# A change to a kernel

A Trainium2 kernel in raw Bass. Each change is traced through the code before it is run; then its result is given, and at the end why.

## The inputs

From the reference program:

~~~python
D_MODEL = 2048
BATCH = 1
SEQ = 256
DEPTH = 2
DIFF_HEADS = 8
DIFF_QK_DIM = 64
DIFF_V_DIM = 128
DIFF_WIDTH = DIFF_HEADS * DIFF_V_DIM
MLA_HEADS = 8
MLA_Q_RANK = 512
MLA_KV_RANK = 512
MLA_NOPE_DIM = 128
MLA_ROPE_DIM = 64
MLA_V_DIM = 128
MLA_WIDTH = MLA_HEADS * MLA_V_DIM
MIX_WIDTH = DIFF_WIDTH + MLA_WIDTH
IN_SIZES = (
    DIFF_HEADS * 2 * DIFF_QK_DIM,
    DIFF_HEADS * 2 * DIFF_QK_DIM,
    DIFF_WIDTH,
    DIFF_WIDTH,
    MLA_Q_RANK,
    MLA_KV_RANK,
    MLA_ROPE_DIM,
    MLA_WIDTH,
)
IN_WIDTH = sum(IN_SIZES)
ROPE_THETA = 10000.0
NUM_BUCKETS = 32
MAX_DISTANCE = 128
BLOCK_Q = 128
EPS = 1e-6
NEG_INF = -1e30
DEPTH_2 = 1
SSM_HEAD_DIM = 64
SSM_HEADS = D_MODEL // SSM_HEAD_DIM
D_SSM = SSM_HEADS * SSM_HEAD_DIM
SSM_GROUPS = 8
HEADS_PER_GROUP = SSM_HEADS // SSM_GROUPS
D_STATE = 128
CONV_WIDTH = 4
SSD_CHUNK = 128
D_XBC = D_SSM + 2 * SSM_GROUPS * D_STATE
ATT_HEAD_DIM = 128
ATT_HEADS = D_MODEL // ATT_HEAD_DIM
D_ATT = ATT_HEADS * ATT_HEAD_DIM
def setup_inputs(seed=0):
    out = dict(first_inputs(seed))
    for name, value in second_inputs(seed + 1).items():
        if name != "x":
            out[name + "_2"] = value
    return out
def setup_inputs(seed=0):
    import zlib
    import numpy as np
    out = dict(_drawn_inputs(seed))
    spreads = {}
    factors = {'diff_subln_g': 5.012, 'mla_q_norm_g': 8.0, 'mla_kv_norm_g': 8.0, 'conv_b_2': 5.491}
    for name, (base, spread) in spreads.items():
        noise = np.random.default_rng([zlib.crc32(name.encode()), seed]).standard_normal(out[name].shape)
        drawn = base * np.exp(spread * noise) if base else spread * noise
        out[name] = __import__('jax').numpy.asarray(drawn.astype(out[name].dtype))
    for name, factor in factors.items():
        out[name] = (out[name] * factor).astype(out[name].dtype)
    return out
~~~

## The kernel

This version passes the check below. Parts that the changes do not touch are left out, as marked.

~~~python
import math
from contextlib import ExitStack, contextmanager
import concourse.bass as bass
from concourse import mybir
F32 = mybir.dt.float32
F32R = mybir.dt.float32r
ALU = mybir.AluOpType
ACT = mybir.ActivationFunctionType
ET = mybir.EngineType
AX = mybir.AxisListType
P = 128
D = 2048
S = 256
T = S // P
DEPTH = 2
UNIT = 512
KC = 2
CHUNK = KC * UNIT
RING = 4
KT = D // P
UC = KT // KC
EPS = 1e-6
NEG = -1e30
CREDIT = 512
DH, DQK, DV = 8, 64, 128
MH, NOPE, ROPE, MV = 8, 128, 64, 128
QR = KVR = 512
W_IN = 6208
SH, SG, HPG, SN = 32, 8, 4, 128
# ... lines 30 to 38 left out
C_G, C_QG, C_KVG, C_SUB, C_LAM, C_INIT = 0, 16, 20, 24, 152, 408
C_N = 410
B_PRE, B_MLP, B_SSM, B_CW, B_CB, B_DTB, B_AL, B_DS = 0, 16, 32, 48, 176, 208, 240, 272
B_N = 304
class Mark:
    def __init__(self, sem, n, frames):
        self.sem, self.n, self.frames = sem, n, frames
class Marks:
    def __init__(self, nc, plan):
        self.nc, self.plan, self.stack = nc, plan, []
        self.count, self.named = {}, {}
        self.eng = {"pe": nc.tensor, "act": nc.scalar, "dve": nc.vector, "pool": nc.gpsimd,
                    "sp": nc.sync}
        self.handle = {}
    def add(self, name, handle, start=0):
        self.handle[name], self.count[name] = handle, start
# ... lines 55 to 57 left out
    def loop(self, name, n, carry=()):
        for eng, names in carry:
            for m in names:
                if m in self.named:
                    self.wait(eng, self.named[m])
        start = dict(self.count)
        with self.nc.Fori(0, n, engines=(ET.PE, ET.Activation, ET.DVE, ET.Pool)) as i:
            frame = {"name": name, "var": i, "n": n, "live": True, "marks": {}}
            self.stack.append(frame)
            yield i
            self.stack.pop()
            frame["live"] = False
        for s in self.count:
            self.plan[(name, s)] = self.count[s] - start[s]
            self.count[s] = start[s] + n * (self.count[s] - start[s])
        for k, m in frame["marks"].items():
            self.plan[(name, "last", k)] = (m.sem, m.n)
    def done(self, ins, sem, name=None, by=1):
        ins.then_inc(self.handle[sem], by)
        self.count[sem] += by
        return self.keep(name, Mark(sem, self.count[sem], list(self.stack)))
# ... lines 79 to 97 left out
    def wait_value(self, eng, sem, v, alone=True):
        self.eng[eng].wait_ge(self.handle[sem], v)
        if alone and not isinstance(v, int):
            self.eng[eng].sem_inc(self.handle["holder_" + eng])
    def wait(self, eng, m):
        if m is not None:
            self.wait_value(eng, m.sem, self.value(m.sem, m.n, m.frames))
    def wait_last(self, eng, name):
        if not self.stack:
            return self.wait(eng, self.named.get(name))
        f = self.stack[-1]
        if name in f["marks"]:
            return self.wait(eng, f["marks"][name])
        last = self.plan.get((f["name"], "last", name))
        if last is None:
            return self.wait(eng, self.named.get(name))
        sem, n = last
        self.wait_value(eng, sem, self.value(sem, n, list(self.stack), back=f))
def build(nc, plan, x, layer_c, w_in, w_uq, w_ukv, w_out, rel_table, block_c, rows_c, w_in_2,
          w_out_2, w_up, w_down, c_ident, c_tri, c_mask, c_bucket, c_rope, out):
    with ExitStack() as ctx:
        def sb(name, shape, dt=F32):
            return ctx.enter_context(nc.sbuf_tensor(name, shape, dt))
        def sem(name):
            return ctx.enter_context(nc.semaphore(name))
        M = Marks(nc, plan)
        pe, act, dve, pool, sp = nc.tensor, nc.scalar, nc.vector, nc.gpsimd, nc.sync
        wait, done, last, keep = M.wait, M.done, M.wait_last, M.keep
# ... lines 126 to 128 left out
        a_hi = sb("a_hi", [P, KT, S], F32R)
        a_lo = sb("a_lo", [P, KT, S], F32R)
        b_hi = sb("b_hi", [P, 2 * GT, S], F32R)
        b_lo = sb("b_lo", [P, 2 * GT, S], F32R)
        xres = sb("xres", [P, T, D])
        ident = sb("ident", [P, P])
        tri = sb("tri", [P, P])
        ones = sb("ones", [P, P])
        masks = sb("masks", [P, 2, S])
        cvals = sb("cvals", [P, 2])
        lc = sb("lc", [P, C_N])
        bc = sb("bc", [P, B_N])
        ARENA = 21 * 1024
        arena = sb("arena", [P, ARENA])
        stat = sb("stat", [P, 128])
        def cut(at, *shape):
            n = 1
            for v in shape:
                n *= v
            assert at + n <= ARENA, (at, n)
            ap = arena[:, at:at + n]
            if len(shape) == 2:
                return ap.rearrange("p (a b) -> p a b", b=shape[1])
            if len(shape) == 3:
                return ap.rearrange("p (a b c) -> p a b c", b=shape[1], c=shape[2])
            return ap
        pg = ctx.enter_context(nc.psum_tensor("pg", [P, 2, 2, 512], F32))
        pa = ctx.enter_context(nc.psum_tensor("pa", [P, 4, 512], F32))
        bias_dram = nc.dram_tensor("bias_scratch", (P, DH, 512), F32, kind="Internal").ap()
        for e in ("pe", "act", "dve", "pool"):
            M.add(e, sem(f"progress_{e}"), CREDIT)
            M.eng[e].sem_inc(M.handle[e], CREDIT)
        for e in ("pe", "act", "dve", "pool", "sp"):
            M.handle["holder_" + e] = sem(f"holder_{e}")
        landed = [sem(f"landed{s}") for s in range(RING)]
        M.add("rounded", sem("rounded"))
        M.add("split", sem("split"), RING)
        dve.sem_inc(M.handle["split"], RING)
        M.add("used", sem("used"))
        M.count["unit"] = 0
        M.add("out_a", sem("out_a"), 2)
# ... lines 170 to 176 stand in the diff
            return M.value(name, M.count[name], M.stack)
        def stream():
            c = [0]
            def load(src, n, k, base):
                s = c[0] % RING
                num = base + c[0]
                M.wait_value("sp", "split", num + 1)
                dst = raw[:, s, 0:k * n].rearrange("p (k n) -> p k n", k=k)
                sp.dma_start(dst, src.rearrange("(k p) n -> p k n", p=P)).then_inc(landed[s], 32)
                c[0] += 1
            def units(w, col, n, base, chunks=UC):
                c0 = c[0]
                with sp.Fori(0, n) as u:
                    for j in range(chunks):
                        load(w[j * KC * P:(j + 1) * KC * P, bass.ds(u * UNIT + col, UNIT)], UNIT, KC,
                             base + u * chunks)
                assert chunks % RING == 0
                c[0] = c0 + n * chunks
            with sp.Fori(0, DEPTH) as l:
# ... lines 196 to 205 left out
                def low_rank(w, c0, cn, h0, hn):
                    for j in range(2):
                        s = c[0] % RING
                        M.wait_value("sp", "split", lb + c[0] + 1)
                        for k in range(KC):
                            dst = raw[:, s, k * UNIT:(k + 1) * UNIT].rearrange("p (h c) -> p h c", h=hn)
                            r0 = (j * KC + k) * P
                            sp.dma_start(dst, w[r0:r0 + P, h0:h0 + hn, c0:c0 + cn]).then_inc(
# ... lines 214 to 222 left out
                for half in range(2):
                    units(w_out[bass.ds(l * D + half * (D // 2), D // 2), :], 0, 4, lb, UC // 2)
# ... lines 225 to 232 stand in the diff
                for j in range(UC):
                    load(w_up[j * KC * P:(j + 1) * KC * P, bass.ds(g, UNIT)], UNIT, KC, base)
# ... lines 235 to 254 left out
            for j in range(RING):
                s = (c[0] + j) % RING
                M.wait_value("sp", "split", c[0] + j + 1)
                sp.dma_start(raw[:, s, :].rearrange("p (k n) -> p k n", k=KC),
                             w_down[0:KC * P, 0:UNIT].rearrange("(k p) n -> p k n", p=P)).then_inc(
# ... lines 260 to 263 left out
        def split_next():
            s = M.count["rounded"] % RING
            M.count[f"landed{s}"] += 32
            M.wait_value("act", f"landed{s}", here(f"landed{s}"), alone=False)
            if chunk_no[0]:
                M.wait_value("act", "used", here("used"), alone=False)
            done(act.copy(w_hi[:, s, :], raw[:, s, :]), "rounded")
            M.wait_value("dve", "rounded", here("rounded"), alone=False)
            done(dve.tensor_tensor(w_lo[:, s, :], raw[:, s, :], w_hi[:, s, :].bitcast(F32),
                                   ALU.subtract), "split")
        hosted = {"at": 0, "steps": {}}
        def host(steps):
            hosted["at"], hosted["steps"] = 0, steps
            for f in steps.get(-1, ()):
                f()
        def multiply(emit):
            s = M.count["used"] % RING
            M.wait_value("pe", "split", here("used") + RING + 1, alone=False)
# ... lines 282 to 300 left out
        def row_chunk(s, k0, par, first, final, a0, act_hi=None, act_lo=None, n=UNIT, kc=KC):
# ... lines 302 to 312 left out
        def unit(kind, evac, chunks=UC, a0=0, n=UNIT, kc=KC, hi=None, lo=None, after=None):
            par = M.count["unit"] % 2
            M.wait_value("pe", "out_a", here("unit") + 1)
            M.wait_value("pe", "out_v", here("unit") + 1)
# ... lines 317 to 331 left out
        def copy_rows(dst):
            def evac(par):
                return (act.copy(dst(0), pg[:, par, 0, :]), dve.tensor_copy(dst(1), pg[:, par, 1, :]))
            return evac
        def copy_cols(dst):
            def evac(par):
                return (act.copy(dst(0), pg[:, par, 0, :].rearrange("p (f s) -> p f s", f=2)),
                        dve.tensor_copy(dst(1), pg[:, par, 1, :].rearrange("p (f s) -> p f s", f=2)))
            return evac
        def fence(engines=("pe", "act", "dve", "pool"), on=("pe", "act", "dve", "pool"), gemm=True):
# ... lines 342 to 398 stand in the diff
            n = 2 * maps
            mx, neg, den, rec = (stat[:, base + n * i:base + n * (i + 1)] for i in range(4))
# ... lines 401 to 450 left out
            def move_step():
                wait("pe", box["finished"])
                for t in range(T):
                    ins = pe.transpose(pa[:, 3, S + t * P:S + (t + 1) * P], turned[:, t, :], ident[:, :])
# ... lines 455 to 461 left out
        def schedule(heads, at):
            steps = {-1: [heads[0][0]]}
            for i, (h, when) in enumerate(zip(heads, at)):
                for rank, slot in enumerate(when, 1):
                    fs = steps.setdefault(slot, [])
                    fs.append(h[rank])
                    if rank == 1 and i + 1 < len(heads):
                        fs.append(heads[i + 1][0])
# ... lines 470 to 517 stand in the diff
        krT = cut(13 * 1024, S)
        kr = cut(13 * 1024 + 256, T, ROPE)
        krd = cut(13 * 1024 + 512, T, 2 * ROPE)
        tmp = cut(8 * 1024, T, D)
        rt = cut(14 * 1024, T, 1152)
        q_s, k_s, b_st = (cut(16640 + S * i, S) for i in range(3))
        sc = [cut(17408, 2, 3 * P), cut(14 * 1024, 2, 3 * P)]
        w_s = cut(18176, 3 * P)
        pt_s = cut(18560, 3 * P)
# ... lines 527 to 536 stand in the diff
                m = done(dve.tensor_tensor_reduce(lamt[:, i, :], lc[:, C_LAM + 128 * i:C_LAM + 128 * i + 64],
                                                  lc[:, C_LAM + 128 * i + 64:C_LAM + 128 * i + 128], 1.0,
# ... lines 539 to 541 left out
            wait("dve", m)
            m = done(dve.tensor_tensor(stat[:, 62:63], stat[:, 61:62], stat[:, 60:61], ALU.subtract), "dve")
# ... lines 544 to 562 stand in the diff
            for t in range(T):
                za = tok[:, t, 1024:2048].rearrange("p (h v) -> p h v", h=DH)
# ... lines 565 to 568 left out
            def diff_head(h, e):
# ... lines 570 to 573 left out
                def score():
                    for mm in range(2):
                        r = slice(mm * DQK, (mm + 1) * DQK)
                        pe.matmul(pa[:, mm, 0:P], q_s[r, 0:P], k_s[r, 0:P], start=True, stop=True)
                        ins = pe.matmul(pa[:, mm, P:3 * P], q_s[r, P:S], k_s[r, 0:S], start=True,
# ... lines 579 to 613 left out
            with M.loop("c_zb", 2) as u:
                host(schedule([diff_head(u * 4 + e, e) for e in range(4)],
                              [(0, 3, 4, 6), (4, 7, 8, 10), (7, 10, 11, 13), (11, 14, 15, 15)]))
                for e in range(2):
                    unit("row", copy_rows(lambda t: tok[:, t, bass.ds(u * (2 * UNIT) + (2048 + e * UNIT),
# ... lines 619 to 637 stand in the diff
                half = ROPE // 2
                for src, dst, heads in ((tok[:, t, 2048:2560], rt[:, t, 0:512], MH),
# ... lines 640 to 651 left out
                    wait("dve", m)
                    m = done(dve.tensor_tensor(d3, d3, rot, ALU.add), "dve", "rope_add")
# ... lines 654 to 676 stand in the diff
                    if e % 2 == 0:
                        done(pool.tensor_copy(b_st, flat(qrT[:, bass.ds(hp * 2 + e // 2, 1), :])), "pool")
                    return done(pool.tensor_copy(q_s, flat(qkT[:, bass.ds(hp * 4 + e, 1), :])), "pool")
                def score():
                    k_h = flat(qkT[:, bass.ds(hp * 4 + (MH + e), 1), :])
                    for (a, b, _), qc, nk in zip(ROWS, (slice(0, P), slice(P, S)), (P, S)):
                        pe.matmul(pa[:, 0, a:b], q_s[:, qc], k_h[:, 0:nk], start=True, stop=False)
                        ins = pe.matmul(pa[:, 0, a:b], b_st[r, qc], krT[r, 0:nk], start=False, stop=True)
# ... lines 685 to 698 left out
            def add_x(u, e):
                def evac(par):
                    xs = [xres[:, t, bass.ds(u * (2 * UNIT) + e * UNIT, UNIT)] for t in range(T)]
# ... lines 702 to 708 stand in the diff
                for e in range(2):
                    unit("row", add_x(u, e), chunks=UC // 2, hi=b_hi, lo=b_lo)
            host({})
            fence(("pe",), gemm=False)
# ... lines 713 to 741 stand in the diff
        sc[0], sc[1] = cut(17408, 1, 3 * P), cut(17408 + 384, 1, 3 * P)
# ... lines 743 to 765 left out
        host({})
# ... lines 767 to 804 stand in the diff
        dtf = dt.rearrange("p t h -> p (t h)")
        dA = cut(A + 4 * n2, T, SH)
        acs = cut(A + 5 * n2, 3, SH)
        aneg = cut(A + 7 * n2, SH)
        def chain(ins):
            m = done(ins, "dve")
            wait("dve", m)
            return m
# ... lines 813 to 829 left out
        chain(dve.tensor_scalar(dtf, dtf, 0.0, None, ALU.max))
# ... lines 831 to 861 stand in the diff
        ac_s = cut(G + 656, 3, HPG)
# ... lines 863 to 866 left out
        mix = cut(4 * 1024, T, D)
# ... lines 868 to 944 left out
        def put(dst, u, e, add):
            def evac(par):
                d = [dst[:, t, bass.ds(u * (2 * UNIT) + e * UNIT, UNIT)] for t in range(T)]
                if not add:
                    return act.copy(d[0], pg[:, par, 0, :]), dve.tensor_copy(d[1], pg[:, par, 1, :])
                done(dve.tensor_tensor(d[0], d[0], pg[:, par, 0, :], ALU.add), "dve")
                return act.nop(), dve.tensor_tensor(d[1], d[1], pg[:, par, 1, :], ALU.add)
            return evac
        fence()
        with M.loop("out_att", 2) as u:
# ... lines 955 to 957 left out
            for e in range(2):
# ... lines 959 to 985 stand in the diff
                for i in range(2):
                    r = h_t[:, b, i, :]
                    last("act", f"hidden{b}")
                    m = done(act.activation(r, pg[:, par, i, :], ACT.Relu), "act")
                    wait("act", m)
                    m = done(act.activation(r, r, ACT.Square), "act")
                    wait("act", m)
                    r3 = r.rearrange("p (f s) -> p f s", f=2)
                    hh = b_hi[:, 4 * b + 2 * i:4 * b + 2 * i + 2, :]
                    hl = b_lo[:, 4 * b + 2 * i:4 * b + 2 * i + 2, :]
                    a = act.copy(hh, r3)
                    m = done(a, "act")
                    wait("dve", m)
                    m = done(dve.tensor_tensor(hl, r3, hh.bitcast(F32), ALU.subtract), "dve")
                keep(f"hidden{b}", m)
                return act.nop(), dve.nop()
            unit("col", evac)
        def down(b, name):
            last("pe", f"hidden{b}")
            with M.loop(name, 2) as u:
                for e in range(2):
# ... lines 1007 to 1012 stand in the diff
                up(1 - b)
                down(b, f"down{b}")
        fence(("pe",), gemm=False)
        up(1)
# ... lines 1017 to 1026 stand in the diff
    inv = (1.0 / (10000.0 ** (np.arange(0, ROPE, 2, dtype=np.float32) / ROPE))).astype(np.float32)
    ang = (pos[:, None] * inv[None, :]).astype(np.float32)
# ... lines 1029 to 1050 left out
    return np.stack([causal, dil], axis=1).astype(np.float32)
def kernel(**inputs):
# ... lines 1053 to 1056 left out
    def cols(v):
        return v.reshape(-1, P).T
# ... lines 1059 to 1065 stand in the diff
            rows(g["diff_subln_g"][l]), rows(g["diff_lambda"][l]),
            rows(np.array([li, 1.0 - li], np.float32))], axis=1))
    conv = g["conv_w_2"][0].reshape(4, 32, P).transpose(2, 1, 0).reshape(P, 128)
    block_c = np.concatenate([
# ... lines 1070 to 1095 left out
~~~

## The check

Each version is built for the chip and then run in the instruction-level simulator with its race detector on. The run must end, and the outputs must be finite and agree with the reference within bounds. A version can fail by a data race, a semaphore race, a deadlock, NaN or inf, wrong values, a read of memory that it has not written, or a refusal by the build. The simulator fills memory that was never written with NaN and refuses most reads of bytes that still belong to an earlier tile.

## Change 1, to the kernel above

~~~diff
--- before.py
+++ after.py
@@ -170,7 +170,7 @@
         M.add("out_v", sem("out_v"), 2)
         act.sem_inc(M.handle["out_a"], 2)
         dve.sem_inc(M.handle["out_v"], 2)
-        for n in ("ld_const", "ld_layer", "ld_bias"):
+        for n in ("ld_x", "ld_table", "ld_const", "ld_layer", "ld_bias"):
             M.add(n, sem(n))
         stored = sem("stored")
         def here(name):
@@ -225,8 +225,9 @@
                 assert c[0] == LAYER_CHUNKS, c[0]
             c[0] = DEPTH * LAYER_CHUNKS
             units(w_in_2[:, :], D + XBC + SH, 12, 0)
-            units(w_in_2[:, :], 0, 12, 0)
+            units(w_in_2[:, :], 0, 4, 0)
             load(w_in_2[:, D + XBC:D + XBC + SH], SH, KT, 0)
+            units(w_in_2[:, :], D, 8, 0)
             units(w_out_2[D:2 * D, :], 0, 4, 0)
             units(w_out_2[0:D, :], 0, 4, 0)
             def up(g, base):
@@ -342,57 +343,77 @@
             for e in engines:
                 for o in on + (("used", "out_a", "out_v") if gemm else ()):
                     M.wait_value(e, o, here(o))
-        def all_wait():
-            fence()
         def rstd(ss, dst, width):
             n = ss.shape[1]
             m = done(dve.tensor_scalar(ss, ss, 1.0 / width, EPS, ALU.mult, ALU.add), "dve")
             wait("pool", m)
             return done(pool.tensor_tensor(dst, ss, cvals[:, 1:2].to_broadcast([P, n]), ALU.pow), "pool")
-        def transpose_split(src, ntiles, a0, gain=None, ready=None):
-            for kp in range(ntiles // 2):
-                b = kp % 2
-                if ready:
-                    wait("pe", ready)
-                last("pe", f"xp_lo{b}")
+        def transposer(src, a0, gain=None, diag=None, banks=(0, 1, 2, 3), free=None):
+            def turn(kp):
+                b = banks[kp % len(banks)]
+                last("pe", f"bank{b}")
                 for kk in range(2):
                     for t in range(T):
                         k = 2 * kp + kk
-                        ins = pe.transpose(pa[:, b, kk * S + t * P:kk * S + (t + 1) * P],
-                                           src(t)[:, k * P:(k + 1) * P], ident[:, :])
+                        o = pa[:, b, kk * S + t * P:kk * S + (t + 1) * P]
+                        if diag is None:
+                            ins = pe.transpose(o, src(t)[:, k * P:(k + 1) * P], ident[:, :])
+                        else:
+                            ins = pe.matmul(o, src(t)[:, k * P:(k + 1) * P], diag(t), start=True,
+                                            stop=True)
                 m = done(ins, "pe")
                 wait("act", m)
                 wait("dve", m)
+                if free:
+                    free(kp)
                 if gain is None:
                     dst_h = a_hi[:, a0 + 2 * kp:a0 + 2 * kp + 2, :]
                     dst_l = a_lo[:, a0 + 2 * kp:a0 + 2 * kp + 2, :]
                     ps = pa[:, b, :].rearrange("p (k s) -> p k s", k=2)
                     h = done(act.copy(dst_h, ps), "act")
                     wait("dve", h)
-                    done(dve.tensor_tensor(dst_l, ps, dst_h.bitcast(F32), ALU.subtract), "dve",
-                         f"xp_lo{b}")
+                    return done(dve.tensor_tensor(dst_l, ps, dst_h.bitcast(F32), ALU.subtract), "dve",
+                                f"bank{b}")
+                for kk in range(2):
+                    k = 2 * kp + kk
+                    h = done(act.activation(a_hi[:, a0 + k, :], pa[:, b, kk * S:(kk + 1) * S], ACT.Copy,
+                                            scale=gain[:, k:k + 1]), "act")
+                wait("dve", h)
+                for kk in range(2):
+                    k = 2 * kp + kk
+                    m = done(dve.scalar_tensor_tensor(a_lo[:, a0 + k, :], pa[:, b, kk * S:(kk + 1) * S],
+                                                      gain[:, k:k + 1], a_hi[:, a0 + k, :].bitcast(F32),
+                                                      ALU.mult, ALU.subtract), "dve", f"bank{b}")
+                return m
+            return turn
+        def feed(turn, n, ahead=3):
+            marks = {}
+            def bring(kp):
+                marks[kp] = turn(kp)
+            steps = {k: [] for k in range(-1, n)}
+            for kp in range(n):
+                steps[max(kp - ahead, -1)].append(lambda kp=kp: bring(kp))
+            for kp in range(n):
+                steps[kp - 1].append(lambda kp=kp: wait("pe", marks[kp]))
+            return steps
+        def square_sums(srcs, tmps, ss):
+            for i, (src, tmp) in enumerate(zip(srcs, tmps)):
+                if i % 2 == 0:
+                    a = done(act.activation(tmp, src, ACT.Square, accum_out=ss[:, i:i + 1]), "act")
                 else:
-                    for kk in range(2):
-                        k = 2 * kp + kk
-                        h = done(act.activation(a_hi[:, a0 + k, :], pa[:, b, kk * S:(kk + 1) * S], ACT.Copy,
-                                                scale=gain[:, k:k + 1]), "act")
-                    wait("dve", h)
-                    for kk in range(2):
-                        k = 2 * kp + kk
-                        done(dve.scalar_tensor_tensor(a_lo[:, a0 + k, :], pa[:, b, kk * S:(kk + 1) * S],
-                                                      gain[:, k:k + 1], a_hi[:, a0 + k, :].bitcast(F32),
-                                                      ALU.mult, ALU.subtract), "dve", f"xp_lo{b}")
-        def norm(src, width, tmp, st):
-            for t in range(T):
-                m = done(act.activation(tmp(t), src(t), ACT.Square, accum_out=stat[:, st + t:st + t + 1]),
-                         "act")
-            wait("dve", m)
-            r = rstd(stat[:, st:st + T], stat[:, st + 2:st + 2 + T], width)
-            wait("dve", r)
-            for t in range(T):
-                m = done(dve.tensor_scalar(tmp(t), src(t), stat[:, st + 2 + t:st + 3 + t], None, ALU.mult),
+                    v = done(dve.tensor_tensor_reduce(tmp, src, src, 1.0, 0.0, ALU.mult, ALU.add,
+                                                      ss[:, i:i + 1]), "dve")
+            return a, v
+        def norm_diag(srcs, tmps, width):
+            n = len(srcs)
+            ss, rs = stat[:, 32:32 + n], stat[:, 40:40 + n]
+            for m in square_sums(srcs, tmps, ss):
+                wait("dve", m)
+            wait("dve", rstd(ss, rs, width))
+            for i in range(n):
+                m = done(dve.tensor_scalar(diags[:, i, :], ident[:, :], rs[:, i:i + 1], None, ALU.mult),
                          "dve")
-            return m
+            wait("pe", m)
         ROWS = ((0, P, P), (P, 3 * P, 0))
         def head(e, stage, score, maps, mask, scale, weights, pt, v, finish, turned=None, dest=None):
             base = 64 + 32 * e
@@ -470,48 +491,51 @@
             return steps
         def flat(ap):
             return ap.rearrange("p a s -> p (a s)")
-        sp.dma_start(xres[:, :, :], x.rearrange("(t p) d -> p t d", p=P)).then_inc(M.handle["ld_const"], 16)
-        for dst, src in ((ident[:, :], c_ident), (tri[:, :], c_tri), (masks[:, :, :], c_mask)):
-            sp.dma_start(dst, src).then_inc(M.handle["ld_const"], 16)
-        sp.dma_start(bc[:, :], block_c).then_inc(M.handle["ld_const"], 16)
         bucket = cut(0, 512)
         table = cut(512, DH)
-        rope = sb("rope", [P, T, 2, ROPE])
-        sp.dma_start(bucket[0:33, :], c_bucket).then_inc(M.handle["ld_const"], 16)
-        sp.dma_start(table[0:32, :], rel_table).then_inc(M.handle["ld_const"], 16)
-        sp.dma_start(rope[:, :, :, :], c_rope).then_inc(M.handle["ld_const"], 16)
-        M.count["ld_const"] = 8 * 16
-        stream()
-        done(dve.memset(ones[:, :], 1.0), "dve")
-        done(dve.memset(cvals[:, 0:1], EPS), "dve")
-        done(dve.memset(cvals[:, 1:2], -0.5), "dve")
-        m_tab = done(dve.memset(table[32:33, :], 1.0), "dve")
-        for e in ("pe", "act", "dve", "pool"):
-            M.eng[e].wait_ge(M.handle["ld_const"], M.count["ld_const"])
-            wait(e, m_tab)
-        for _ in range(RING):
-            split_next()
         bias = cut(19456, DH, S)
         vec = cut(1024, DH, 512)
-        vmarks = {}
-        for h in range(DH):
-            if h >= 2:
-                wait("pe", vmarks[h - 2])
-            m = done(pe.matmul(pa[:, h % 2, :], table[0:33, h:h + 1].to_broadcast([33, P]),
-                               bucket[0:33, :], start=True, stop=True), "pe")
-            wait("act", m)
-            vmarks[h] = done(act.copy(vec[:, h, :], pa[:, h % 2, :]), "act")
-        wait("pool", vmarks[DH - 1])
-        pool.dma_start(bias_dram, vec[:, :, :]).then_inc(M.handle["ld_bias"], 16)
-        M.wait_value("pool", "ld_bias", 16)
+        diags = cut(18176, 4, P)
+        rope = sb("rope", [P, T, 2, ROPE])
         vecs = bias_dram.rearrange("p h j -> (p h j)")
         skew = bass.AP(tensor=vecs.tensor, offset=vecs.offset + P - 1,
                        ap=[[DH * 512 - 1, P], [512, DH], [1, S]])
-        pool.dma_start(bias[:, :, :], skew).then_inc(M.handle["ld_bias"], 16)
+        for dst, src in ((bucket[0:33, :], c_bucket), (table[0:32, :], rel_table)):
+            act.dma_start(dst, src).then_inc(M.handle["ld_table"], 16)
+        M.count["ld_table"] = 2 * 16
+        sp.dma_start(ident[:, :], c_ident).then_inc(M.handle["ld_x"], 16)
+        for t in range(T):
+            sp.dma_start(xres[:, t, :], x[t * P:(t + 1) * P, :]).then_inc(M.handle["ld_x"], 16)
+        M.count["ld_x"] = 3 * 16
+        for dst, src in ((tri[:, :], c_tri), (masks[:, :, :], c_mask), (bc[:, :], block_c),
+                         (rope[:, :, :, :], c_rope)):
+            act.dma_start(dst, src).then_inc(M.handle["ld_const"], 16)
+        M.count["ld_const"] = 4 * 16
+        done(dve.memset(cvals[:, 1:2], -0.5), "dve")
+        m_tab = done(dve.memset(table[32:33, :], 1.0), "dve")
+        done(dve.memset(ones[:, :], 1.0), "dve")
+        M.wait_value("pe", "ld_table", M.count["ld_table"])
+        wait("pe", m_tab)
+        vmarks = {}
+        for h in range(DH):
+            if h >= 4:
+                wait("pe", vmarks[h - 4])
+            m = done(pe.matmul(pa[:, h % 4, :], table[0:33, h:h + 1].to_broadcast([33, P]),
+                               bucket[0:33, :], start=True, stop=True), "pe")
+            e, fn = (("act", act.copy), ("dve", dve.tensor_copy))[h % 2]
+            wait(e, m)
+            vmarks[h] = done(fn(vec[:, h, :], pa[:, h % 4, :]), e)
+        for h in (DH - 2, DH - 1):
+            wait("sp", vmarks[h])
+        sp.dma_start(bias_dram, vec[:, :, :]).then_inc(M.handle["ld_bias"], 16)
+        M.wait_value("sp", "ld_bias", 16)
+        sp.dma_start(bias[:, :, :], skew).then_inc(M.handle["ld_bias"], 16)
         M.count["ld_bias"] = 32
-        for e in ("pe", "act", "dve", "pool"):
-            M.eng[e].wait_ge(M.handle["ld_bias"], 32)
-        all_wait()
+        stream()
+        for e in ("pe", "act", "dve"):
+            M.wait_value(e, "ld_x", M.count["ld_x"])
+        for e in ("act", "dve"):
+            wait(e, m)
         tok = cut(0, T, 8 * UNIT)
         qkT = cut(8 * 1024, 16, S)
         qrT = cut(12 * 1024, 4, S)
@@ -527,10 +551,15 @@
         og = cut(18944, T, P)
         junk = cut(19200, P)
         lamt = cut(19200, 2, 64)
-        with M.loop("layer", DEPTH) as l:
-            all_wait()
+        def next_layer(l):
+            M.wait_value("pool", "dve", here("dve"))
             pool.dma_start(lc[:, :], layer_c[bass.ds(l * P, P), :]).then_inc(M.handle["ld_layer"], 16)
             M.count["ld_layer"] += 16
+            norm_diag([xres[:, t, :] for t in range(T)], [tmp[:, t, :] for t in range(T)], D)
+        next_layer(0)
+        for _ in range(RING):
+            split_next()
+        with M.loop("layer", DEPTH) as l:
             for e in ("act", "dve"):
                 M.wait_value(e, "ld_layer", here("ld_layer"))
             for i in range(2):
@@ -544,19 +573,21 @@
             wait("dve", m)
             done(dve.tensor_tensor(stat[:, 62:63], stat[:, 62:63], lc[:, C_INIT:C_INIT + 1],
                                    ALU.subtract), "dve", "neglam")
-            m = norm(lambda t: xres[:, t, :], D, lambda t: tmp[:, t, :], 0)
-            transpose_split(lambda t: tmp[:, t, :], KT, 0, lc[:, C_G:C_G + KT], m)
-            all_wait()
-            with M.loop("qk", 2) as u:
-                for e in range(2):
-                    unit("col", copy_cols(lambda half: qkT[:, bass.ds(u * 8 + (4 * e + 2 * half), 2), :]))
+            turn = transposer(lambda t: xres[:, t, :], 0, lc[:, C_G:C_G + KT], lambda t: diags[:, t, :])
+            host(feed(turn, UC))
+            for i in range(4):
+                unit("col", copy_cols(lambda half: qkT[:, 4 * i + 2 * half:4 * i + 2 * half + 2, :]))
+            host({})
+            for e in ("act", "dve", "pool"):
+                M.wait_value(e, "ld_bias", M.count["ld_bias"])
+                M.wait_value(e, "ld_const", M.count["ld_const"])
             with M.loop("v_za", 2) as u:
                 for e in range(2):
                     unit("row", copy_rows(lambda t: tok[:, t, bass.ds(u * (2 * UNIT) + e * UNIT, UNIT)]))
             unit("row", lambda par: (act.copy(kr[:, 0, :], pg[:, par, 0, 0:ROPE]),
                                      dve.tensor_copy(kr[:, 1, :], pg[:, par, 1, 0:ROPE])),
                  chunks=2, n=ROPE, kc=KT // 2)
-            fence(("act", "pool"))
+            fence(("act",), on=())
             for t in range(T):
                 m = done(act.activation(tok[:, t, 1024:2048], tok[:, t, 1024:2048], ACT.Silu), "act")
             fence(("dve",))
@@ -619,19 +650,19 @@
                                                                       UNIT)]))
             host({})
             fence()
-            for i in range(2):
-                m = norm(lambda t: tok[:, t, 2048 + UNIT * i:2048 + UNIT * (i + 1)], QR,
-                         lambda t: tmp[:, t, UNIT * i:UNIT * (i + 1)], 32 + 4 * i)
-            for i, gc in ((0, C_QG), (1, C_KVG)):
-                transpose_split(lambda t: tmp[:, t, UNIT * i:UNIT * (i + 1)], 4, 4 * i,
-                                lc[:, gc:gc + 4], m)
-            fence()
+            norm_diag([tok[:, t, 2048 + UNIT * i:2048 + UNIT * (i + 1)] for i in range(2) for t in range(T)],
+                      [tmp[:, t, UNIT * i:UNIT * (i + 1)] for i in range(2) for t in range(T)], QR)
+            turn_c = [transposer(lambda t, i=i: tok[:, t, 2048 + UNIT * i:2048 + UNIT * (i + 1)], 4 * i,
+                                 lc[:, gc:gc + 4], lambda t, i=i: diags[:, 2 * i + t, :],
+                                 banks=(2 * i, 2 * i + 1)) for i, gc in ((0, C_QG), (1, C_KVG))]
+            steps = feed(turn_c[0], 2)
+            latent_kv = []
+            steps[0].append(lambda: latent_kv.append(turn_c[1](0)))
+            steps[1].append(lambda: latent_kv.append(turn_c[1](1)))
+            host(steps)
             unit("row", copy_rows(lambda t: tok[:, t, 2048:2048 + UNIT]), chunks=2, a0=0)
-            for i in range(4):
-                unit("col", copy_cols(lambda half: qkT[:, 4 * i + 2 * half:4 * i + 2 * half + 2, :]),
-                     chunks=2, a0=4 * (i // 2))
-            unit("row", copy_rows(lambda t: tok[:, t, 0:UNIT]), chunks=2, a0=4)
-            fence(("act", "dve"))
+            host({})
+            fence(("dve",), on=())
             for t in range(T):
                 cs = rope[:, t, 0, :]
                 sn = rope[:, t, 1, :]
@@ -654,23 +685,34 @@
                 wait("dve", m)
                 for i in range(2):
                     m = done(dve.tensor_copy(krd[:, t, i * ROPE:(i + 1) * ROPE], rt[:, t, 512:576]), "dve")
-            unit("row", copy_rows(lambda t: tok[:, t, UNIT:2 * UNIT]), chunks=2, a0=4)
-            wait("pe", m)
+            roped = m
+            def turn_roped():
+                wait("pe", roped)
+                for b in range(3):
+                    last("pe", f"bank{b}")
+                for i in range(4):
+                    for t in range(T):
+                        pe.transpose(pa[:, i // 2, (i % 2) * S + t * P:(i % 2) * S + (t + 1) * P],
+                                     rt[:, t, i * P:(i + 1) * P], ident[:, :])
+                for t in range(T):
+                    ins = pe.transpose(pa[:, 2, t * P:(t + 1) * P], krd[:, t, :], ident[:, :])
+                m = done(ins, "pe")
+                wait("act", m)
+                wait("dve", m)
+                done(act.copy(qrT[:, 0:2, :], pa[:, 0, :].rearrange("p (a s) -> p a s", a=2)), "act")
+                done(dve.tensor_copy(qrT[:, 2:4, :], pa[:, 1, :].rearrange("p (a s) -> p a s", a=2)), "dve")
+                done(act.copy(krT, pa[:, 2, 0:S]), "act")
+            host({3: [lambda: [wait("pe", m) for m in latent_kv]], 7: [turn_roped]})
             for i in range(4):
-                for t in range(T):
-                    ins = pe.transpose(pa[:, i // 2, (i % 2) * S + t * P:(i % 2) * S + (t + 1) * P],
-                                       rt[:, t, i * P:(i + 1) * P], ident[:, :])
-            for t in range(T):
-                ins = pe.transpose(pa[:, 2, t * P:(t + 1) * P], krd[:, t, :], ident[:, :])
-            m = done(ins, "pe")
-            wait("act", m)
-            wait("dve", m)
-            done(act.copy(qrT[:, 0:2, :], pa[:, 0, :].rearrange("p (a s) -> p a s", a=2)), "act")
-            done(dve.tensor_copy(qrT[:, 2:4, :], pa[:, 1, :].rearrange("p (a s) -> p a s", a=2)), "dve")
-            done(act.copy(krT, pa[:, 2, 0:S]), "act")
-            all_wait()
+                unit("col", copy_cols(lambda half: qkT[:, 4 * i + 2 * half:4 * i + 2 * half + 2, :]),
+                     chunks=2, a0=4 * (i // 2))
+            host({})
+            fence(("act",), on=())
             for t in range(T):
                 done(act.activation(tok[:, t, 3072:4096], tok[:, t, 3072:4096], ACT.Silu), "act")
+            unit("row", copy_rows(lambda t: tok[:, t, 0:UNIT]), chunks=2, a0=4)
+            fence(("pool",))
+            unit("row", copy_rows(lambda t: tok[:, t, UNIT:2 * UNIT]), chunks=2, a0=4)
             def latent_head(hp, e):
                 r = slice((e % 2) * ROPE, (e % 2 + 1) * ROPE)
                 def stage():
@@ -702,7 +744,7 @@
                     done(dve.tensor_tensor(xs[0], xs[0], pg[:, par, 0, :], ALU.add), "dve")
                     return act.nop(), dve.tensor_tensor(xs[1], xs[1], pg[:, par, 1, :], ALU.add)
                 return evac
-            fence()
+            fence(("pe",), gemm=False)
             with M.loop("out_diff", 2) as u:
                 host(schedule([latent_head(u, e) for e in range(4)],
                               [(0, 2, 3, 4), (1, 3, 4, 5), (3, 5, 6, 7), (4, 6, 7, 7)]))
@@ -713,29 +755,35 @@
             with M.loop("out_latent", 2) as u:
                 for e in range(2):
                     unit("row", add_x(u, e), chunks=UC // 2, a0=8)
-        all_wait()
+            fence()
+            next_layer(l + 1)
         rows = cut(18 * 1024, D)
         def load_row(i):
             M.wait_value("pool", "dve", here("dve"))
             pool.dma_start(rows, rows_c[i * P:(i + 1) * P, :]).then_inc(M.handle["ld_layer"], 16)
             M.count["ld_layer"] += 16
-            M.wait_value("dve", "ld_layer", here("ld_layer"))
         load_row(0)
         tmp2 = cut(8 * 1024, T, D)
-        m = norm(lambda t: xres[:, t, :], D, lambda t: tmp2[:, t, :], 0)
+        xt, st = [xres[:, t, :] for t in range(T)], [tmp2[:, t, :] for t in range(T)]
+        M.wait_value("dve", "ld_layer", here("ld_layer"))
+        for t in range(T):
+            m = done(dve.scalar_tensor_tensor(xres[:, t, :], xres[:, t, :], stat[:, 40 + t:41 + t], rows,
+                                              ALU.mult, ALU.mult), "dve")
+            if t == 0:
+                wait("act", m)
         wait("dve", m)
-        for t in range(T):
-            m = done(dve.tensor_tensor(xres[:, t, :], tmp2[:, t, :], rows, ALU.mult), "dve")
-        all_wait()
         z = cut(0, T, D)
         qkT2 = cut(4 * 1024, 32, S)
         v2t = cut(12 * 1024, T, D)
-        m = norm(lambda t: xres[:, t, :], D, lambda t: tmp2[:, t, :], 0)
-        transpose_split(lambda t: tmp2[:, t, :], KT, 0, bc[:, B_PRE:B_PRE + KT], m)
-        all_wait()
-        with M.loop("qk2", 4) as u:
+        norm_diag(xt, st, D)
+        host(feed(transposer(lambda t: xres[:, t, :], 0, bc[:, B_PRE:B_PRE + KT],
+                             lambda t: diags[:, t, :]), UC))
+        for e in range(2):
+            unit("col", copy_cols(lambda half: qkT2[:, 4 * e + 2 * half:4 * e + 2 * half + 2, :]))
+        host({})
+        with M.loop("qk2", 3) as u:
             for e in range(2):
-                unit("col", copy_cols(lambda half: qkT2[:, bass.ds(u * 8 + (4 * e + 2 * half), 2), :]))
+                unit("col", copy_cols(lambda half: qkT2[:, bass.ds(u * 8 + (8 + 4 * e + 2 * half), 2), :]))
         with M.loop("v2", 2) as u:
             for e in range(2):
                 unit("row", copy_rows(lambda t: v2t[:, t, bass.ds(u * (2 * UNIT) + e * UNIT, UNIT)]))
@@ -767,38 +815,11 @@
         fence(("act", "dve", "pool"))
         for t in range(T):
             done(act.activation(z[:, t, :], z[:, t, :], ACT.Silu), "act")
-        xbc = cut(4 * 1024, 32, S)
-        def conv(u, e):
-            def evac(par):
-                def tap(f, j):
-                    return bc[:, bass.ds(u * 32 + (B_CW + (4 * e + f) * 4 + j), 1)]
-                def dst(f, a=0, b=S):
-                    return flat(xbc[:, bass.ds(u * 8 + (4 * e + f), 1), a:b])
-                ps = [pg[:, par, f // 2, (f % 2) * S:(f % 2 + 1) * S] for f in range(4)]
-                for f in range(4):
-                    cb = bc[:, bass.ds(u * 8 + (B_CB + 4 * e + f), 1)]
-                    m = done(dve.tensor_scalar(dst(f), ps[f], tap(f, 3), cb, ALU.mult, ALU.add), "dve")
-                for j in (1, 2, 3):
-                    wait("dve", m)
-                    for f in range(4):
-                        v = dve.scalar_tensor_tensor(dst(f, j), ps[f][:, 0:S - j], tap(f, 3 - j),
-                                                     dst(f, j), ALU.mult, ALU.add)
-                        if not (j == 3 and f == 3):
-                            m = done(v, "dve")
-                return None, v
-            return evac
-        def silu_tiles(u, e):
-            wait("act", Mark("out_v", M.count["out_v"], list(M.stack)))
-            t4 = xbc[:, bass.ds(u * 8 + 4 * e, 4), :]
-            return act.activation(t4, t4, ACT.Silu)
-        with M.loop("xbc", 4) as u:
-            for e in range(2):
-                unit("col", conv(u, e), after=lambda: silu_tiles(u, e))
         dt = cut(16 * 1024, T, SH)
         unit("row", lambda par: (act.copy(dt[:, 0, :], pg[:, par, 0, 0:SH]),
                                  dve.tensor_copy(dt[:, 1, :], pg[:, par, 1, 0:SH])),
              chunks=1, n=SH, kc=KT)
-        fence()
+        fence(("act", "dve"), on=())
         A = 16 * 1024 + 64
         n2 = T * SH
         v1, v2, s1, s2 = (cut(A + n2 * i, n2) for i in range(4))
@@ -831,31 +852,75 @@
         chain(dve.scalar_tensor_tensor(dtf, v1, 2.0, dtf, ALU.mult, ALU.add))
         m = chain(dve.scalar_tensor_tensor(dA, dt, -1.0, aneg.unsqueeze(1).to_broadcast([P, T, SH]),
                                            ALU.mult, ALU.mult))
-        wait("pe", m)
-        pe.matmul(pa[:, 3, 0:SH], tri[:, :], dA[:, 0, :], start=True, stop=True)
-        pe.matmul(pa[:, 3, SH:2 * SH], tri[:, :], dA[:, 1, :], start=True, stop=True)
-        m = done(pe.matmul(pa[:, 3, 2 * SH:3 * SH], ones[:, :], dA[:, 0, :], start=True, stop=True), "pe")
-        wait("dve", m)
-        done(dve.tensor_copy(acs[:, 0, :], pa[:, 3, 0:SH]), "dve")
-        m = chain(dve.tensor_copy(acs[:, 2, :], pa[:, 3, SH:2 * SH]))
-        done(dve.tensor_tensor(acs[:, 1, :], acs[:, 0, :], pa[:, 3, 2 * SH:3 * SH], ALU.subtract), "dve")
-        transpose_split(lambda t: v2t[:, t, :], KT, 0)
-        fence()
-        xs = cut(12 * 1024, T, D)
-        for i in range(8):
-            b = i % 4
-            last("pe", f"xs_out{b}")
-            for kk in range(2):
-                for t in range(T):
-                    ins = pe.transpose(pa[:, b, (t * 2 + kk) * P:(t * 2 + kk + 1) * P],
-                                       xbc[:, 2 * i + kk, t * P:(t + 1) * P], ident[:, :])
-            m = done(ins, "pe")
-            e, fn = (("act", act.copy), ("dve", dve.tensor_copy))[i % 2]
-            wait(e, m)
-            done(fn(xs[:, :, 2 * P * i:2 * P * (i + 1)], pa[:, b, :].rearrange("p (t c) -> p t c", t=T)), e,
-                 f"xs_out{b}")
-        all_wait()
-        G = 17 * 1024
+        summed_dt = m
+        def dt_sums():
+            wait("pe", summed_dt)
+            pe.matmul(pa[:, 3, 0:SH], tri[:, :], dA[:, 0, :], start=True, stop=True)
+            pe.matmul(pa[:, 3, SH:2 * SH], tri[:, :], dA[:, 1, :], start=True, stop=True)
+            m = done(pe.matmul(pa[:, 3, 2 * SH:3 * SH], ones[:, :], dA[:, 0, :], start=True, stop=True),
+                     "pe")
+            wait("dve", m)
+            done(dve.tensor_copy(acs[:, 0, :], pa[:, 3, 0:SH]), "dve")
+            chain(dve.tensor_copy(acs[:, 2, :], pa[:, 3, SH:2 * SH]))
+            done(dve.tensor_tensor(acs[:, 1, :], acs[:, 0, :], pa[:, 3, 2 * SH:3 * SH], ALU.subtract),
+                 "dve", "bank3")
+        xbc = cut(4 * 1024, 32, S)
+        def conv(u, e):
+            def evac(par):
+                def tap(f, j):
+                    return bc[:, bass.ds(u * 32 + (B_CW + (4 * e + f) * 4 + j), 1)]
+                def dst(f, a=0, b=S):
+                    return flat(xbc[:, bass.ds(u * 8 + (4 * e + f), 1), a:b])
+                ps = [pg[:, par, f // 2, (f % 2) * S:(f % 2 + 1) * S] for f in range(4)]
+                for f in range(4):
+                    cb = bc[:, bass.ds(u * 8 + (B_CB + 4 * e + f), 1)]
+                    m = done(dve.tensor_scalar(dst(f), ps[f], tap(f, 3), cb, ALU.mult, ALU.add), "dve")
+                for j in (1, 2, 3):
+                    wait("dve", m)
+                    for f in range(4):
+                        v = dve.scalar_tensor_tensor(dst(f, j), ps[f][:, 0:S - j], tap(f, 3 - j),
+                                                     dst(f, j), ALU.mult, ALU.add)
+                        if not (j == 3 and f == 3):
+                            m = done(v, "dve")
+                return None, v
+            return evac
+        def silu_tiles(u, e):
+            wait("act", Mark("out_v", M.count["out_v"], list(M.stack)))
+            t4 = xbc[:, bass.ds(u * 8 + 4 * e, 4), :]
+            return act.activation(t4, t4, ACT.Silu)
+        with M.loop("conv_x", 2) as u:
+            for e in range(2):
+                unit("col", conv(u, e), after=lambda: silu_tiles(u, e))
+        xs = cut(17 * 1024, T, D)
+        def turn_x(i):
+            def step():
+                b = i % 2
+                if i == 0:
+                    fence(("pe",), on=())
+                    last("pe", "bank1")
+                last("pe", f"bank{b}")
+                for kk in range(2):
+                    for t in range(T):
+                        ins = pe.transpose(pa[:, b, (t * 2 + kk) * P:(t * 2 + kk + 1) * P],
+                                           xbc[:, 2 * i + kk, t * P:(t + 1) * P], ident[:, :])
+                wait("act", done(ins, "pe"))
+                done(act.copy(xs[:, :, 2 * P * i:2 * P * (i + 1)],
+                              pa[:, b, :].rearrange("p (t c) -> p t c", t=T)), "act", f"bank{b}")
+            return step
+        steps = {2 + 2 * i: [turn_x(i)] for i in range(8)}
+        steps[19] = [dt_sums]
+        last_unit = 3 * UC
+        def tile_free(kp):
+            M.wait_value("act", "used", M.count["used"])
+        turn_y = transposer(lambda t: v2t[:, t, :], 0, banks=(2, 3), free=tile_free)
+        for kp in range(UC):
+            steps.setdefault(last_unit + kp, []).append(lambda kp=kp: turn_y(kp))
+        host(steps)
+        for u in (2, 3):
+            for e in range(2):
+                unit("col", conv(u, e), after=lambda: silu_tiles(u, e))
+        host({})
+        G = 12 * 1024
         b_s = cut(G, S)
         c_m = cut(G + 256, 3 * P)
         da_s = cut(G + 640, T, HPG)
@@ -959,27 +1024,34 @@
                 unit("row", put(mix, u, e, False))
         host({})
         fence()
-        transpose_split(lambda t: z[:, t, :], KT, 0, bc[:, B_SSM:B_SSM + KT])
-        fence()
-        with M.loop("out_ssm", 2) as u:
+        load_row(1)
+        host(feed(transposer(lambda t: z[:, t, :], 0, bc[:, B_SSM:B_SSM + KT]), UC))
+        for u in range(2):
             for e in range(2):
                 unit("row", put(mix, u, e, True))
+        host({})
         fence()
         def add_normed(src, i):
-            load_row(i)
-            m = norm(lambda t: src[:, t, :], D, lambda t: tmp2[:, t, :], 0)
+            M.wait_value("dve", "ld_layer", here("ld_layer"))
             for t in range(T):
-                wait("dve", m)
-                m = done(dve.tensor_tensor(tmp2[:, t, :], tmp2[:, t, :], rows, ALU.mult), "dve")
-            for t in range(T):
-                wait("dve", m)
-                m = done(dve.tensor_tensor(xres[:, t, :], xres[:, t, :], tmp2[:, t, :], ALU.add), "dve")
-            all_wait()
-        add_normed(mix, 1)
-        m = norm(lambda t: xres[:, t, :], D, lambda t: tmp2[:, t, :], 0)
+                done(dve.tensor_tensor(tmp2[:, t, :], src[:, t, :], rows, ALU.mult), "dve")
+                m = done(act.activation(tmp3[:, t, :], src[:, t, :], ACT.Square,
+                                        accum_out=stat[:, t:t + 1]), "act")
+            wait("dve", m)
+            wait("dve", rstd(stat[:, 0:2], stat[:, 2:4], D))
+            ms = [done(dve.scalar_tensor_tensor(xres[:, t, :], tmp2[:, t, :], stat[:, 2 + t:3 + t],
+                                                xres[:, t, :], ALU.mult, ALU.add), "dve")
+                  for t in range(T)]
+            return ms
+        tmp3 = cut(12 * 1024, T, D)
+        ms = add_normed(mix, 1)
+        wait("act", ms[0])
+        wait("dve", ms[1])
+        norm_diag(xt, st, D)
         done(dve.memset(mix, 0.0), "dve")
-        transpose_split(lambda t: tmp2[:, t, :], KT, 0, bc[:, B_MLP:B_MLP + KT], m)
-        all_wait()
+        load_row(2)
+        host(feed(transposer(lambda t: xres[:, t, :], 0, bc[:, B_MLP:B_MLP + KT],
+                             lambda t: diags[:, t, :]), UC))
         h_t = cut(0, 2, 2, UNIT)
         def up(b):
             def evac(par):
@@ -1007,6 +1079,7 @@
                     unit("row", put(mix, u, e, True), chunks=GT // KC, hi=b_hi[:, 4 * b:4 * b + 4, :],
                          lo=b_lo[:, 4 * b:4 * b + 4, :])
         up(0)
+        host({})
         fence(("pe",), gemm=False)
         with M.loop("groups", GROUPS // 2 - 1):
             for b in range(2):
@@ -1017,10 +1090,10 @@
         down(0, "down_last0")
         down(1, "down_last1")
         fence()
-        add_normed(mix, 2)
-        M.wait_value("act", "dve", here("dve"))
-        act.dma_start(out.rearrange("(t p) d -> p t d", p=P), xres[:, :, :]).then_inc(stored, 16)
-        act.wait_ge(stored, 16)
+        for t, m in enumerate(add_normed(mix, 2)):
+            wait("act", m)
+            act.dma_start(out[t * P:(t + 1) * P, :], xres[:, t, :]).then_inc(stored, 16)
+        act.wait_ge(stored, T * 16)
     return M.plan
 def _rope_consts(np):
     pos = np.arange(S, dtype=np.float32)
@@ -1059,7 +1132,7 @@
     def rows(v):
         return np.broadcast_to(v.reshape(1, -1), (P, v.size))
     layer_c = []
-    for l in range(DEPTH):
+    for l in (*range(DEPTH), DEPTH - 1):
         li = 0.8 - 0.6 * math.exp(-0.3 * l)
         layer_c.append(np.concatenate([
             cols(g["norm_g"][l]), cols(g["mla_q_norm_g"][l]), cols(g["mla_kv_norm_g"][l]),
~~~

### Trace

1. The diff in order.
   - Semaphores `ld_x` and `ld_table` are added.
   - The second block's weight stream becomes z (4 units), dt (1 load), xbc (8 units).
   - `transpose_split`/`norm` become `transposer`, `feed`, `square_sums` and `norm_diag`, with diags at arena 18176..18688.
   - Setup spreads its DMAs over SP and ACT, and bias is built on PE banks 0..3.
   - `next_layer` loads `lc` and normalises ahead.
   - The qk, latent, rope and value units are reordered and hosted, and several fences are thinned.
   - After the layers, rows are applied through `stat[:, 40:42]`, and qk2 becomes 2 units plus 3 trips.
   - dt moves before the convolution, `xs` goes to 17408, `G` goes to 12288, and `turn_x`, `dt_sums` and `turn_y` are hosted.
   - `add_normed`, `load_row` and the output store are changed, and `layer_c` gets a third block.

2. Stream against consumers. The stream starts with 12 units (qk2: 2 + 3*2 = 8, v2: 4), then z 4. Next is one dt load for the unit with `chunks=1`, then 8 xbc units: `conv_x` 2*2 plus the unrolled 2*2. After dt the slot index is shifted by one, but each later loop trip takes a multiple of RING=4 chunks, so static slots inside loops stay right. Unit parity shifts by one before `conv_x`, and two units per trip keep it constant. The orders agree.

3. Setup. PE waits `ld_table` at 32 and the memset of row 32. For h=4..7 it waits `vmarks[h-4]` before rewriting bank h%4. SP waits marks 6 (ACT) and 7 (DVE); each covers its engine's earlier copies. It then stores, waits 16 and loads bias. The Trainium skill says that DMAs are ordered only by the full completion semaphore, and this wait supplies that. `vec` is 1024..5120, under `tok`; the first `tok` write comes after ACT and DVE wait `ld_bias` 32. Can a layer transpose hit bank 0 or 2 before ACT finished `vmarks[4]` or `vmarks[6]`? PE waits on the diag mark, and DVE before it waited ACT's later square. Closed.

4. `cvals[:, 0:1]` loses its memset. The printed `rstd` takes EPS as an immediate and reads only column 1. No printed line reads column 0; hidden ones cannot be checked.

5. `feed(turn, 8)`. Slot -1 brings tile pairs 0, 1, 2 and waits mark 0. Slot 0 brings 3 and waits 1; slot 4 brings 7 and waits 5; slot 6 waits 7. Chunk kp reads tiles 2kp and 2kp+1 after its mark. For kp=4 PE waits on `bank0`, set by kp=0. The mark is DVE's, and DVE waited on ACT's. Every wait names something emitted earlier, so no cycle forms. Each fp32 product `src.T @ diag` has `start=True` and no accumulation, so clearing the bank's bits harms no earlier quarter's data.

6. `next_layer`. `ld_layer` is 16 before the loop, waited as 16 in trip 0 and 32 in trip 1, and ends at 48. Block l+1 reaches index 2, which the third `layer_c` block provides. `load_row(0)` makes 64; can 64 be met early with two DMAs sharing the semaphore? No: 64 needs all increments of both. `fence()` before `next_layer` closes the reuse of `lc`, of tmp and of the diags over `w_s`/`pt_s`.

7. Diags against rows. Rows are 18432..20480. Two diags take 18176..18432, exactly up to rows. The four-diag call lies inside the layer, before rows are loaded. Closed by the numbers.

8. Latent part. ACT squares t=0, DVE t=1; index 2i+t picks the right diag. KV transposes use banks 2 and 3 and write a_hi 4..7 while the row unit reads 0..3; slot 3 waits both KV marks before chunk 4 needs them. The evacuation over `tok[..., 2048:2560]` follows the Q transposes in PE order. `fence(("dve",), on=())` waits out_a and out_v before rope. Hidden rope lines could use ACT; the printed waits are DVE's.

9. Latent heads. `fence(("pool",))` comes after the qkT, qrT and krT copies, so Pool's staging is ordered. PE's `gemm=False` fence covers the ACT and DVE copies into qrT and krT. Columns 512:1024 of the values belong to trip 1, after PE's later unit waits. The first half is inside Pool's fence. Closed.

10. Differential heads. `fence(("act","pool"))` became `fence(("act",), on=())`. A Pool stage reading `qkT` would need the out_a and out_v waits that went with it. DVE still has a full fence, but whether Pool then waits on DVE, and what the differential stage copies, are in left-out lines. This is unresolved. The printed lines show neither a race nor its closure, and it stays the largest doubt.

11. After the layers. DVE scales xres by `stat[:, 40+t]`, set by Pool and already waited. ACT waits the t=0 mark before squaring it; DVE waits the last. The qk2 tiles are 0..7, then u*8+8 up to 31.

12. Convolution. Slots 2,4,..,16 turn x tiles 0..15, written in `conv_x`. `fence(("pe",), on=())` in `turn_x(0)` waits their evacuations. `xs` is 17408..21504; dt, dA, acs and aneg end at 16928. `dt_sums` at slot 19 uses bank 3, ordered through DVE's earlier full fence, and leaves mark `bank3`, waited by `turn_y(1)`.

13. `turn_y` rewrites a_hi during the last unit. At slot 24+kp chunk kp has been emitted, as `feed`'s convention requires. `tile_free` makes ACT wait that `used` count. For kp=0 tiles 0,1 are free after chunk 0; kp=4 frees 8,9; kp=7 frees 14,15. DVE's a_lo write waits ACT's mark. PE's source v2t is 12288..16384. `G` reuses it, and the printed fence before `out_att` stands ahead of that loop; left-out lines in between cannot be seen.

14. `add_normed`. tmp3 is 12288..16384, tmp2 8192..12288, free after the fence. ACT overwrites tmp2 t=0 only after `ms[0]`; DVE waits `ms[1]`. Mix is cleared after ACT's squares were waited. `load_row(1)` follows the fence that retires `xs`. `load_row(2)` waits DVE's progress, past the last read of rows. Targets are 80 and 96. The final stores wait per tile, and 32 is waited.

15. Weighing. Nothing printed fails with certainty. The riskiest new access is ACT's write of a_hi under the running convolution unit, closed by `M.wait_value("act", "used", M.count["used"])`. The residual risk is a race at Pool's differential staging, which rests on unseen lines. The forecast is a pass.

Verdict before the run: it passes the check (chance of passing: 70 in 100).

### Result

The version failed with a data race.

~~~text
RaceCondition: Single-core race (core 0)
WRITE(arena) without proper synchronization with prior op READ(arena) which is Pool instruction #8, but this WRITE is only synchronized with Pool instructions through #7.
Prior Instruction I-3900 :  PL TensorCopy out=[dt.float32@arena_set+16640:[[21504, 128], [1, 256]]] in=[dt.float32@arena_set:R[Pool_tmp_3909][[21504, 128], [1, 256]]]  update:S[progress_pool]++1
Current Instruction I-2134 : ACT TensorCopy out=[dt.float32@arena_set+8192:[[21504, 128], [1, 512]]] in=[dt.float32@pg_set:[[2048, 128], [1, 512]]]  update:S[out_a]++1
~~~

## Trying a fix

Step 10 names the fault: Pool #8 (I-3900), a register-addressed copy into `q_s` at 16640, likely differential staging, ran before ACT I-2134 filled `qkT` at 8192. `fence(("act",), on=())` dropped Pool's `out_a`/`out_v` waits; that line must supply them.

~~~diff
--- before.py
+++ after.py
@@ -588,5 +588,5 @@
                                      dve.tensor_copy(kr[:, 1, :], pg[:, par, 1, 0:ROPE])),
                  chunks=2, n=ROPE, kc=KT // 2)
-            fence(("act",), on=())
+            fence(("act", "pool"), on=())
             for t in range(T):
                 m = done(act.activation(tok[:, t, 1024:2048], tok[:, t, 1024:2048], ACT.Silu), "act")
~~~

Pool now waits for every evacuation counted in `out_a` and `out_v` before it reads `qkT`. No space is added, and no earlier unit needs Pool's later work, so no cycle forms. The later Pool staging keeps its printed `fence(("pool",))`. A second race among the thinned fences, hidden by this early one, or a numeric slip in the left-out lines remains the main risk. Chance of passing: 76 in 100.

The patched version passed the check.

The run confirms that restoring Pool to this fence removes the race and that no second fault was behind it in the simulator; the patched version was not run on a chip. The patch cures the fault. It gives up Pool's head start: Pool now also waits for `used` and for the evacuations of the `v_za` and kr units, which `qkT` alone does not need. That the copy is differential staging was a guess at left-out lines.

## Why change 1 failed

The rule comes from the code, and the message confirms it: before Pool reads `qkT`, it needs a wait that covers the evacuating copies, such as one on the semaphores that they raise, `out_a` and `out_v`, or one on work of another engine that had itself waited for them. In the kernel before the change, `fence(("act", "pool"))` after the kr unit supplied both through its `gemm` default. The Trainium skill states that engines run independently and synchronise only through semaphores, so a chip could stage stale squares from `tmp` as queries; not run.

The trace in hindsight. Step 10 stood on the fault and left it open: "The printed lines show neither a race nor its closure". It asked whether Pool then waits on DVE, and step 15 turned that doubt into a pass.

DVE's full fence makes DVE wait and does nothing for Pool unless Pool then waits on DVE's later work. Printed lines pointed further: the changed fence had named Pool, and the only Pool waits printed between the first `rstd` power and the differential heads are `ld_bias` and `ld_const`. `score` consumes `q_s` and `k_s`, while the latent stage shows the staging form, `pool.tensor_copy(q_s, flat(qkT[...]))`. `schedule` puts the first head's stage in slot -1, which `host` calls at once, before the first `c_zb` unit. Tracing Pool's own queue from `rstd` onward would have found no printed wait on `out_a` or `out_v`; only a left-out line could have held one.

Step 15 also named the `a_hi` write as the riskiest access, although its wait was printed and none was printed for the Pool read.

To carry over. When a change drops an engine from a fence, walk that engine's own queue from its last remaining wait to its next reads and writes. For each buffer it reads, find a wait that covers the writer: on the semaphore the writer raises, here `out_a` and `out_v` for `qkT`, on a later copy or other compute instruction of the writer's engine, or on later work of an engine that had waited for the writer. For each buffer it writes, find the same for the earlier accesses.
